# A change to a kernel

A Trainium2 kernel in Tile. Each change is traced through the code before it is run; then its result is given, and at the end why.

## The inputs

From the reference program:

~~~python
D_MODEL = 2048
BATCH = 1
SEQ = 256
DEPTH = 1
S5_WIDTH = D_MODEL // 4
S5_GROUP = 16
S5_GROUPS = S5_WIDTH // S5_GROUP
S5_STATE = 64
LRU_WIDTH = 3 * D_MODEL // 4
LRU_HEADS = 12
LRU_HEAD_DIM = LRU_WIDTH // LRU_HEADS
CONV_WIDTH = 4
LRU_C = 8.0
IN_COLS = S5_WIDTH + 2 * LRU_WIDTH + 2 * D_MODEL
MOE_GROUPS = 4
EXPERTS_PER_GROUP = 8
N_EXPERTS = MOE_GROUPS * EXPERTS_PER_GROUP
TOP_K = 2
EXPERT_FF = D_MODEL // 8
NORM_EPS = 1e-6
kernel_name = 'hybrid_s5_rglru_hmoe_block'
~~~

The reference program's inputs, by name, type and shape:

~~~text
x: float32 [1, 256, 2048]
norm_mix_w: float32 [1, 2048]
w_in: float32 [1, 2048, 7680]
b_gate: float32 [1, 4096]
s5_lam_re: float32 [1, 32, 64]
s5_lam_im: float32 [1, 32, 64]
s5_log_step: float32 [1, 32]
s5_b_re: float32 [1, 32, 64, 16]
s5_b_im: float32 [1, 32, 64, 16]
s5_c_re: float32 [1, 32, 16, 64]
s5_c_im: float32 [1, 32, 16, 64]
s5_d: float32 [1, 512]
s5_w_glu: float32 [1, 512, 512]
s5_b_glu: float32 [1, 512]
lru_conv_w: float32 [1, 4, 1536]
lru_conv_b: float32 [1, 1536]
lru_w_a: float32 [1, 12, 128, 128]
lru_b_a: float32 [1, 1536]
lru_w_x: float32 [1, 12, 128, 128]
lru_b_x: float32 [1, 1536]
lru_lambda: float32 [1, 1536]
w_proj_s5: float32 [1, 512, 2048]
w_proj_lru: float32 [1, 1536, 2048]
w_out: float32 [1, 2048, 2048]
norm_ffn_w: float32 [1, 2048]
w_router_group: float32 [1, 2048, 4]
b_router_group: float32 [1, 4]
w_router_expert: float32 [1, 2048, 32]
b_router_expert: float32 [1, 32]
w_e_gate: float32 [1, 32, 2048, 256]
w_e_up: float32 [1, 32, 2048, 256]
w_e_down: float32 [1, 32, 256, 2048]
norm_final_w: float32 [2048]
~~~

## The kernel

This version passes the check below. Parts that the changes do not touch are left out, as marked.

~~~python
import math
from contextlib import ExitStack
import concourse.bass as bass
import concourse.tile as tile
from concourse import mybir
from concourse.masks import make_identity
from concourse._compat import with_exitstack
F32 = mybir.dt.float32
F32R = mybir.dt.float32r
I32 = mybir.dt.int32
AF = mybir.ActivationFunctionType
ALU = mybir.AluOpType
AX = mybir.AxisListType
PSUM = bass.MemoryType.PSUM
DRAM = bass.MemoryType.DRAM
P = 128
T = 256
D = 2048
KD = 16
HEADS = 12
# ... lines 21 to 25 left out
C_NMIX, C_BGATE, C_S5D, C_BGLU, C_CONVW, C_CONVB, C_BA, C_BX, C_LAM, C_NFFN, C_LRE, C_LIM, C_LST, C_END = (
    0, 16, 48, 52, 56, 104, 116, 128, 140, 152, 168, 184, 200, 216)
@with_exitstack
def block_kernel(
    ctx: ExitStack,
    tc: tile.TileContext,
    x: bass.AP,
    prm_d: bass.AP,
    s5bc_d: bass.AP,
    wr_d: bass.AP,
    br_d: bass.AP,
    wfin_d: bass.AP,
    w_in: bass.AP,
    w_ax: bass.AP,
    w_glu: bass.AP,
    w_ps5: bass.AP,
    w_plru: bass.AP,
    w_out: bass.AP,
    w_exp: bass.AP,
    out: bass.AP,
):
    nc = tc.nc
    V, A, G, PE = nc.vector, nc.scalar, nc.gpsimd, nc.tensor
    AHEAD = 4000
    const = ctx.enter_context(tc.tile_pool(name="const", bufs=1))
    units = ctx.enter_context(tc.tile_pool(name="units", bufs=1))
    psum = ctx.enter_context(tc.tile_pool(name="psum", bufs=1, space=PSUM))
    dram = ctx.enter_context(tc.tile_pool(name="dram", bufs=1, space=DRAM))
    x1_d = dram.tile([T, D], F32, name="x1_d")
    uid = [0]
    def nm(s):
        uid[0] += 1
        return f"{s}_{uid[0]}"
    def acc_bank():
        return psum.tile([P, 512], F32, tag="acc", bufs=4, name=nm("acc"))
    def mid_bank():
        return psum.tile([P, 512], F32, tag="mid", bufs=2, name=nm("mid"))
    def aux_bank():
        return psum.tile([P, 512], F32, tag="aux", bufs=2, name=nm("aux"))
    ident = const.tile([P, P], F32, name="ident")
    make_identity(nc, ident)
# ... lines 67 to 71 left out
    def split(src, n, pool=units):
        hi = pool.tile([P, 1024], F32R, tag="whi", bufs=4, name=nm("whi"))
        lo = pool.tile([P, 1024], F32R, tag="wlo", bufs=4, name=nm("wlo"))
        with tc.high_priority(AHEAD):
            A.activation(hi[:, :n], src, AF.Copy)
            V.tensor_tensor(lo[:, :n], src, hi[:, :n].bitcast(F32), op=ALU.subtract)
        return hi, lo
    def mm3(ps, whi, wlo, ahi, alo, first, last):
        PE.matmul(ps, whi, ahi, start=first, stop=False)
        PE.matmul(ps, whi, alo, start=False, stop=False)
        PE.matmul(ps, wlo, ahi, start=False, stop=last)
    def mm3w(ps, ahi, alo, whi, wlo, first, last):
        PE.matmul(ps, ahi, whi, start=first, stop=False)
        PE.matmul(ps, alo, whi, start=False, stop=False)
        PE.matmul(ps, ahi, wlo, start=False, stop=last)
    def rsqrt_small(pool, v, n, tag):
        r = pool.tile([P, n], F32, name=nm(tag))
        t = pool.tile([P, n], F32, name=nm(tag))
        G.tensor_tensor(r, v, mhalf[:, :n], op=ALU.pow)
        V.tensor_tensor(t, r, r, op=ALU.mult)
        V.tensor_tensor(t, t, v, op=ALU.mult)
        V.tensor_scalar(t, t, -0.5, 1.5, op0=ALU.mult, op1=ALU.add)
        V.tensor_tensor(r, r, t, op=ALU.mult)
        return r
    left = ExitStack()
    right = ExitStack()
    brp = left.enter_context(tc.tile_pool(name="brp", bufs=1, reuse_waits="tile"))
    mraw = left.enter_context(tc.tile_pool(name="mraw", bufs=1, reuse_waits="tile"))
    hp = right.enter_context(tc.tile_pool(name="hp", bufs=1, side="right", reuse_waits="tile"))
    tb_ = right.enter_context(tc.tile_pool(name="tb_", bufs=1, side="right", reuse_waits="tile"))
    br_hi = brp.tile([P, KD, T], F32R, name="br_hi")
    br_lo = brp.tile([P, KD, T], F32R, name="br_lo")
    hT_hi = hp.tile([P, KD, T], F32R, name="hT_hi")
    hT_lo = hp.tile([P, KD, T], F32R, name="hT_lo")
    part = hp.tile([P, KD, T], F32, name="part")
    def load_unit(src, n):
        raw = mraw.tile([P, 2048], F32, tag="raw", bufs=3, name=nm("raw"))
        with tc.high_priority(AHEAD):
            nc.sync.dma_start(raw[:, :n], src)
        return raw
    with tc.tile_pool(name="xp", bufs=1, side="right", reuse_waits="tile") as xp:
        xt = xp.tile([P, 2, D], F32, name="xt")
        sq = xp.tile([P, D], F32, name="sq")
# ... lines 115 to 119 left out
        for h in range(2):
            A.activation(sq, xt[:, h, :], AF.Square, accum_out=ss[:, h:h + 1])
            vv = xp.tile([P, 1], F32, name=nm("vv"))
            V.tensor_scalar(vv, ss[:, h:h + 1], 1.0 / D, EPS, op0=ALU.mult, op1=ALU.add)
            r = rsqrt_small(xp, vv, 1, "rs")
            V.tensor_scalar(xt[:, h, :], xt[:, h, :], r, None, op0=ALU.mult)
        for k2 in range(KD // 2):
            ps = acc_bank()
            for kk in range(2):
                k = 2 * k2 + kk
                for h in range(2):
                    PE.transpose(ps[:, kk * T + h * P: kk * T + (h + 1) * P], xt[:, h, k * P:(k + 1) * P], ident)
                src = ps[:, kk * T:(kk + 1) * T]
                A.activation(hT_hi[:, k, :], src, AF.Copy, scale=col(C_NMIX, k))
                V.scalar_tensor_tensor(hT_lo[:, k, :], src, col(C_NMIX, k), hT_hi[:, k, :].bitcast(F32),
                                       op0=ALU.mult, op1=ALU.subtract)
    wks = ExitStack()
    wk = wks.enter_context(tc.tile_pool(name="wk", bufs=1, side="right", reuse_waits="tile"))
    half_b = tb_.tile([P, C_LAM - C_BGATE], F32, name="half_b")
    V.tensor_scalar(half_b, prm[:, C_BGATE:C_LAM], 0.5, None, op0=ALU.mult)
    def hcol(c, i=0):
        c = c - C_BGATE
        return half_b[:, c + i:c + i + 1]
    def exp_parts(z, n, tag):
# ... lines 144 to 146 left out
        V.tensor_scalar(kf, zc, math.log2(math.e), MAGIC, op0=ALU.mult, op1=ALU.add)
        V.tensor_scalar(kf, kf, MAGIC, None, op0=ALU.subtract)
# ... lines 149 to 154 left out
        V.tensor_scalar(ei, kf, 127.0, None, op0=ALU.add)
        V.tensor_scalar(eo, ei, 23, None, op0=ALU.logical_shift_left)
# ... lines 157 to 163 left out
    V.scalar_tensor_tensor(ex, q0, 1.0, E0, op0=ALU.add, op1=ALU.mult)
# ... lines 165 to 169 left out
    V.tensor_scalar(lw, ey, 2.0, None, op0=ALU.add)
    V.reciprocal(lw, lw)
    V.tensor_tensor(lw, lw, ey, op=ALU.mult)
    V.tensor_tensor(lw2, lw, lw, op=ALU.mult)
# ... lines 174 to 176 left out
    V.scalar_tensor_tensor(sp, sp, 2.0, lw, op0=ALU.add, op1=ALU.mult)
    nl = wk.tile([P, 12], F32, name="nl")
    V.tensor_scalar(nl, prm[:, C_LAM:C_LAM + 12], -1.0, 0.0, op0=ALU.mult, op1=ALU.max)
    V.tensor_tensor(sp, sp, nl, op=ALU.add)
    sp2 = tb_.tile([P, 12], F32, name="sp2")
    sp4n = tb_.tile([P, 12], F32, name="sp4n")
    V.tensor_scalar(sp2, sp, 2.0, None, op0=ALU.mult)
# ... lines 184 to 187 left out
    V.tensor_tensor(zr, lre, step, op=ALU.mult)
    V.tensor_tensor(th, lim, step, op=ALU.mult)
    E1, q1 = exp_parts(zr, 16, "e1")
    rho, rm1 = tb_.tile([P, 16], F32, name="rho"), t16("rm1")
    V.scalar_tensor_tensor(rho, q1, 1.0, E1, op0=ALU.add, op1=ALU.mult)
    V.tensor_tensor(rm1, q1, E1, op=ALU.mult)
# ... lines 194 to 196 left out
    V.tensor_scalar(kt, kt, MAGIC, None, op0=ALU.subtract)
# ... lines 198 to 200 left out
    V.tensor_scalar(hx, hx, 0.5, None, op0=ALU.mult)
    V.tensor_tensor(y2, hx, hx, op=ALU.mult)
# ... lines 203 to 208 left out
    V.scalar_tensor_tensor(sn, sn, 1.0, hx, op0=ALU.add, op1=ALU.mult)
    V.tensor_scalar(cs, cs, 1.0, None, op0=ALU.add)
# ... lines 211 to 217 left out
    V.tensor_tensor(omc, sn, sn, op=ALU.mult)
    V.tensor_scalar(omc, omc, 2.0, None, op0=ALU.mult)
    V.tensor_scalar(loc_c[:, :, 1], omc, -1.0, 1.0, op0=ALU.mult, op1=ALU.add)
    V.scalar_tensor_tensor(loc_s[:, :, 1], sn, 2.0, cs, op0=ALU.mult, op1=ALU.mult)
    V.tensor_tensor(nre, rho, omc, op=ALU.mult)
    V.tensor_tensor(nre, rm1, nre, op=ALU.subtract)
    V.tensor_tensor(nim, rho, loc_s[:, :, 1], op=ALU.mult)
    V.tensor_tensor(den, lre, lre, op=ALU.mult)
    V.tensor_tensor(ta, lim, lim, op=ALU.mult)
    V.tensor_tensor(den, den, ta, op=ALU.add)
    V.reciprocal(den, den)
    V.tensor_tensor(ta, nre, lre, op=ALU.mult)
    V.tensor_tensor(tb, nim, lim, op=ALU.mult)
    V.tensor_tensor(ta, ta, tb, op=ALU.add)
    V.tensor_tensor(cre, ta, den, op=ALU.mult)
    V.tensor_tensor(ta, nim, lre, op=ALU.mult)
    V.tensor_tensor(tb, nre, lim, op=ALU.mult)
    V.tensor_tensor(ta, ta, tb, op=ALU.subtract)
    V.tensor_tensor(cim, ta, den, op=ALU.mult)
    bt = tb_.tile([P, 4, 2, P], F32, name="bt")
    cp = tb_.tile([P, 16, 2, 32], F32, name="cp")
    if True:
# ... lines 240 to 242 left out
        G.memset(bpad, 0.0)
        G.memset(cp, 0.0)
        b1 = wk.tile([P, 16, 16], F32, name="b1")
        b2 = wk.tile([P, 16, 16], F32, name="b2")
        creb = cre[:, :, None].to_broadcast([P, 16, 16])
        cimb = cim[:, :, None].to_broadcast([P, 16, 16])
        for ri in range(2):
            V.tensor_tensor(b1, s5bc[:, ri], creb, op=ALU.mult)
            V.tensor_tensor(b2, s5bc[:, 1 - ri], cimb, op=ALU.mult)
            for j in range(2):
                pr = slice(64 * j, 64 * j + 64)
                V.tensor_tensor(bpad[pr, ri, :, 16 * j:16 * j + 16], b1[pr], b2[pr],
                                op=ALU.subtract if ri == 0 else ALU.add)
                V.tensor_scalar(cp[pr, :, ri, 16 * j:16 * j + 16], s5bc[pr, 2 + ri],
                                1.0 if ri == 0 else -1.0, None, op0=ALU.mult)
        for c in range(4):
            ps = aux_bank()
            for ri in range(2):
                PE.transpose(ps[:, ri * P:(ri + 1) * P],
                             bpad[:, ri, 4 * c:4 * c + 4, :].rearrange("p s i -> p (s i)"), ident)
            A.activation(bt[:, c], ps[:, :2 * P].rearrange("p (r n) -> p r n", r=2), AF.Copy)
    pt1 = wk.tile([P, 16, 8], F32, name="pt1")
    pt2 = wk.tile([P, 16, 8], F32, name="pt2")
    def powers(tc_, ts_):
# ... lines 267 to 269 left out
        while n < 16:
            bc = tc_[:, :, n:n + 1].to_broadcast([P, 16, n])
            bs = ts_[:, :, n:n + 1].to_broadcast([P, 16, n])
            ac, as_ = tc_[:, :, 1:n + 1], ts_[:, :, 1:n + 1]
            oc, os_ = tc_[:, :, n + 1:2 * n + 1], ts_[:, :, n + 1:2 * n + 1]
            p1, p2 = pt1[:, :, :n], pt2[:, :, :n]
            V.tensor_tensor(p1, ac, bc, op=ALU.mult)
            V.tensor_tensor(p2, as_, bs, op=ALU.mult)
            V.tensor_tensor(oc, p1, p2, op=ALU.subtract)
            V.tensor_tensor(p1, ac, bs, op=ALU.mult)
            V.tensor_tensor(p2, as_, bc, op=ALU.mult)
# ... lines 281 to 287 left out
    V.tensor_tensor(rho16, rho, rho, op=ALU.mult)
    for _ in range(3):
        V.tensor_tensor(rho16, rho16, rho16, op=ALU.mult)
    d_loc = tb_.tile([P, 16, 16], F32, name="d_loc")
    d_blk = tb_.tile([P, 16, 16], F32, name="d_blk")
    V.tensor_copy(d_loc, rho[:, :, None].to_broadcast([P, 16, 16]))
    V.tensor_copy(d_blk, rho16[:, :, None].to_broadcast([P, 16, 16]))
    V.memset(d_loc[:, :, 0], 0.0)
    V.memset(d_blk[:, :, 0], 0.0)
    wks.close()
    mps = ExitStack()
    mp = mps.enter_context(tc.tile_pool(name="mp", bufs=1, side="right", reuse_waits="tile"))
    def in_unit(u):
        raw = load_unit(w_in[u], 2048)
        ps = acc_bank()[:, :T]
        for hf in range(2):
            hi, lo = split(raw[:, hf * 1024:(hf + 1) * 1024], 1024)
            for kk in range(8):
                k = hf * 8 + kk
                cs_ = slice(kk * P, (kk + 1) * P)
                mm3(ps, hi[:, cs_], lo[:, cs_], hT_hi[:, k, :], hT_lo[:, k, :], k == 0, k == KD - 1)
        return ps
    uT = tb_.tile([P, 4, T], F32, name="uT")
    def s5_chunk(c):
        yps[c] = aux_bank()
        SB = 2
        for sb in range(4 // SB):
            bz = mp.tile([P, 2, SB, T], F32, tag="bz", bufs=2, name=nm("bz"))
            gz = mp.tile([P, 2, SB, T], F32, tag="gz", bufs=2, name=nm("gz"))
            s0 = 4 * c + sb * SB
            for i in range(SB):
                s = s0 + i
                q = s % 4
                rows = slice(32 * q, 32 * q + 32)
                ps = mid_bank()
                for ri in range(2):
                    PE.matmul(ps[:, ri * T:(ri + 1) * T], bt[rows, c, ri, :], uT[rows, c, :], start=True, stop=True,
                              tile_position=(32 * q, 0))
                p3 = ps.rearrange("p (r j t) -> p r j t", r=2, t=16)
                lc = loc_c[:, s, None, 0:16].to_broadcast([P, 16, 16])
                ls = loc_s[:, s, None, 0:16].to_broadcast([P, 16, 16])
                tt = mp.tile([P, 2, T], F32, tag="st", bufs=3, name=nm("st"))
# ... lines 330 to 336 left out
                V.tensor_tensor(bz[:, 1, i, :], bz[:, 1, i, :], tt[:, 1], op=ALU.subtract)
            d3 = mp.tile([P, SB * T], F32, tag="d3", bufs=2, name=nm("d3"))
            A.activation(d3.rearrange("p (s j t) -> p s j t", s=SB, t=16),
                         d_loc[:, s0:s0 + SB, None, :].to_broadcast([P, SB, 16, 16]), AF.Copy)
# ... lines 341 to 344 left out
                    V.tensor_tensor_scan(gz[:, ri].rearrange("p s t -> p (s t)"), d3,
                                         bz[:, ri].rearrange("p s t -> p (s t)"), 0.0, op0=ALU.mult, op1=ALU.add)
            scan()
            w = lambda: mp.tile([P, SB, 16], F32, tag="cw", bufs=8, name=nm("cw"))
            bc, bs = blk_c[:, s0:s0 + SB, 0:16], blk_s[:, s0:s0 + SB, 0:16]
            gr, gi = gz4[:, 0, :, :, 15], gz4[:, 1, :, :, 15]
            t1, t2, yr, yi, vr, vi = w(), w(), w(), w(), w(), w()
            V.tensor_tensor(yr, gr, bc, op=ALU.mult)
            V.tensor_tensor(t1, gi, bs, op=ALU.mult)
            V.tensor_tensor(yi, gi, bc, op=ALU.mult)
            V.tensor_tensor(t2, gr, bs, op=ALU.mult)
            V.tensor_tensor(yr, yr, t1, op=ALU.add)
            V.tensor_tensor(yi, yi, t2, op=ALU.subtract)
            fl = lambda t: t.rearrange("p s j -> p (s j)")
            db = fl(d_blk[:, s0:s0 + SB, :])
            V.tensor_tensor_scan(fl(vr), db, fl(yr), 0.0, op0=ALU.mult, op1=ALU.add)
            V.tensor_tensor_scan(fl(vi), db, fl(yi), 0.0, op0=ALU.mult, op1=ALU.add)
            bc, bs = blk_c[:, s0:s0 + SB, 1:16], blk_s[:, s0:s0 + SB, 1:16]
            v_r, v_i = vr[:, :, 0:15], vi[:, :, 0:15]
            t1, t2, yr, yi = w(), w(), w(), w()
            t1, t2, yr, yi = t1[:, :, 0:15], t2[:, :, 0:15], yr[:, :, 0:15], yi[:, :, 0:15]
            V.tensor_tensor(yr, v_r, bc, op=ALU.mult)
            V.tensor_tensor(t1, v_i, bs, op=ALU.mult)
            V.tensor_tensor(yi, v_i, bc, op=ALU.mult)
            V.tensor_tensor(t2, v_r, bs, op=ALU.mult)
            V.tensor_tensor(yr, yr, t1, op=ALU.subtract)
            V.tensor_tensor(yi, yi, t2, op=ALU.add)
            rb = rho[:, s0:s0 + SB, None].to_broadcast([P, SB, 15])
            V.tensor_tensor(yr, yr, rb, op=ALU.mult)
            V.tensor_tensor(yi, yi, rb, op=ALU.mult)
            V.tensor_tensor(bz4[:, 0, :, 1:16, 0], bz4[:, 0, :, 1:16, 0], yr, op=ALU.add)
            V.tensor_tensor(bz4[:, 1, :, 1:16, 0], bz4[:, 1, :, 1:16, 0], yi, op=ALU.add)
            scan()
            lc = loc_c[:, s0:s0 + SB, None, 0:16].to_broadcast([P, SB, 16, 16])
            ls = loc_s[:, s0:s0 + SB, None, 0:16].to_broadcast([P, SB, 16, 16])
            tr = mp.tile([P, SB, T], F32, tag="st", bufs=3, name=nm("so"))
            ti = mp.tile([P, SB, T], F32, tag="st", bufs=3, name=nm("so"))
            V.tensor_tensor(tr.rearrange("p s (j t) -> p s j t", t=16), gz4[:, 1], ls, op=ALU.mult)
            V.tensor_tensor(ti.rearrange("p s (j t) -> p s j t", t=16), gz4[:, 0], ls, op=ALU.mult)
            V.tensor_tensor(bz4[:, 0], gz4[:, 0], lc, op=ALU.mult)
            V.tensor_tensor(bz4[:, 1], gz4[:, 1], lc, op=ALU.mult)
            V.tensor_tensor(bz[:, 0], bz[:, 0], tr, op=ALU.subtract)
            V.tensor_tensor(bz[:, 1], bz[:, 1], ti, op=ALU.add)
            for i in range(SB):
                s = s0 + i
                q = s % 4
                for ri in range(2):
                    PE.matmul(yps[c][32 * q:32 * q + 32, :T], cp[:, s, ri, :], bz[:, ri, i, :],
                              start=(ri == 0), stop=(ri == 1), tile_position=(0, 32 * q))
        V.scalar_tensor_tensor(uT[:, c, :], uT[:, c, :], col(C_S5D, c), yps[c][:, :T], op0=ALU.mult, op1=ALU.add)
    yps = {}
    for c in range(4):
        ps = in_unit(c)
        with tc.high_priority(AHEAD):
            A.activation(uT[:, c, :], ps, AF.Copy)
    s5_chunk(0)
    for h in range(HEADS):
        ps = in_unit(16 + h)
# ... lines 403 to 410 stand in the diff
            for k in range(3):
                n = T - 3 + k
                V.scalar_tensor_tensor(xc[:, 3 - k:], ps_in[:, :n], col(C_CONVW, 12 * k + h), xc[:, 3 - k:],
                                       op0=ALU.mult, op1=ALU.add)
        xh, xl = lt("xh", dt=F32R), lt("xl", dt=F32R)
        A.activation(xh, xc, AF.Copy)
        V.tensor_tensor(xl, xc, xh.bitcast(F32), op=ALU.subtract)
        ps = mid_bank()
        for w in range(2):
            cs_ = slice(off + w * P, off + (w + 1) * P)
            mm3(ps[:, w * T:(w + 1) * T], whi[:, cs_], wlo[:, cs_], xh, xl, True, True)
        tr, ti = lt("tr", bufs=3), lt("ti", bufs=3)
        A.activation(tr, ps[:, :T], AF.Tanh, bias=hcol(C_BA, h), scale=0.5)
        A.activation(ti, ps[:, T:], AF.Tanh, bias=hcol(C_BX, h), scale=0.5)
        p_, a_ = lt("p", bufs=3), lt("a", bufs=3)
        A.activation(p_, tr, AF.Tanh, bias=sp2[:, h:h + 1], scale=sp2[:, h:h + 1])
# ... lines 427 to 433 stand in the diff
        A.activation(p_, p_, AF.Sqrt, scale=0.25)
        A.activation(a_, t_, AF.Copy, bias=1.0)
        V.scalar_tensor_tensor(p_, t_, 2.0, p_, op0=ALU.add, op1=ALU.mult)
        V.memset(p_[:, 0:1], 0.5)
        V.scalar_tensor_tensor(ti, ti, 1.0, xc, op0=ALU.add, op1=ALU.mult)
        V.tensor_tensor(ti, ti, p_, op=ALU.mult)
        V.tensor_tensor_scan(tr, a_, ti, 0.0, op0=ALU.mult, op1=ALU.add)
        V.tensor_tensor(tr, tr, part[:, 4 + h, :], op=ALU.mult)
        A.activation(br_hi[:, 4 + h, :], tr, AF.Copy)
        V.tensor_tensor(br_lo[:, 4 + h, :], tr, br_hi[:, 4 + h, :].bitcast(F32), op=ALU.subtract)
    def gate_lru(d):
        ps = in_unit(44 + d)
        with tc.high_priority(AHEAD):
            A.activation(part[:, d, :], ps, AF.Tanh, bias=hcol(C_BGATE, 16 + d), scale=0.5)
    for h4 in range(3):
        wax = None
        for i2 in range(2):
            st = []
            for i in (2 * i2, 2 * i2 + 1):
                ps = in_unit(4 + 4 * h4 + i)
                if wax is None:
                    raw = load_unit(w_ax[h4], 1024)
                    wax = split(raw[:, :1024], 1024)
                st.append(lru_head(4 * h4 + i, ps, *wax, 256 * i))
# ... lines 458 to 463 stand in the diff
    s5_chunk(3)
    for d in range(KD):
        raw = load_unit(w_plru[d], 1536)
        ps = acc_bank()[:, :T]
        for hf in range(2):
            hi, lo = split(raw[:, hf * 768:(hf + 1) * 768], 768)
            for kk in range(6):
                k = hf * 6 + kk
# ... lines 472 to 477 stand in the diff
    A.activation(y_hi, uT, AF.Copy)
    V.tensor_tensor(y_lo, uT, y_hi.bitcast(F32), op=ALU.subtract)
    raw = load_unit(w_glu, 2048)
    for hf in range(2):
        hi, lo = split(raw[:, hf * 1024:(hf + 1) * 1024], 1024)
        for oo in range(2):
            o = 2 * hf + oo
            ps = acc_bank()[:, :T]
            for k in range(4):
                cs_ = slice((oo * 4 + k) * P, (oo * 4 + k + 1) * P)
                mm3(ps, hi[:, cs_], lo[:, cs_], y_hi[:, k, :], y_lo[:, k, :], k == 0, k == 3)
            tg = hp.tile([P, T], F32, tag="tg", bufs=2, name=nm("tg"))
            A.activation(tg, ps, AF.Tanh, bias=hcol(C_BGLU, o), scale=0.5)
# ... lines 491 to 505 stand in the diff
            for dd in range(2):
                d = 4 * d4 + 2 * hf + dd
                ps = acc_bank()[:, :T]
# ... lines 509 to 579 stand in the diff
    G.affine_select(tri, ones, pattern=[[1, P]], compare_op=ALU.is_gt, fill=0.0, base=0, channel_multiplier=-1)
    val = mo.tile([P, 2, 10], F32, name="val")
    for h in range(2):
        G.iota(val[:, h, 0:1], [[1, 1]], base=1 + h * P, channel_multiplier=1, allow_small_or_imprecise_dtypes=True)
    ssum = mo.tile([P, 2], F32, name="ssum")
    V.tensor_reduce(ssum, ss1, axis=AX.X, op=ALU.add)
# ... lines 586 to 600 stand in the diff
        m = mo.tile([P, 2], F32, name=nm(tag + "m"))
        V.tensor_reduce(m, src, axis=AX.X, op=ALU.max)
        eq = mo.tile([P, 2, n], F32, name=nm(tag + "e"))
        V.tensor_tensor(eq, src, bc(m, n), op=ALU.is_equal)
        io = iota[:, None, :].to_broadcast([P, 2, n])
# ... lines 606 to 614 stand in the diff
    pps = aux_bank()
# ... lines 616 to 686 stand in the diff
                    k = 4 * k4 + kk
                    PE.transpose(pt[:, kk * P:(kk + 1) * P], xg[g][:, k * P:(k + 1) * P], ident)
                wv = prm[:, C_NFFN + 4 * k4:C_NFFN + 4 * k4 + 4, None].to_broadcast([P, 4, P])
                xw = mo.tile([P, 4, P], F32, tag="xw", bufs=2, name=nm("xw"))
                V.tensor_tensor(xw, pt.rearrange("p (k s) -> p k s", k=4), wv, op=ALU.mult)
                ks = slice(4 * k4, 4 * k4 + 4)
                A.activation(xgh[g][:, ks, :], xw, AF.Copy)
                V.tensor_tensor(xgl[g][:, ks, :], xw, xgh[g][:, ks, :].bitcast(F32), op=ALU.subtract)
        acts = {}
        def gate_up(e, mid=None):
# ... lines 697 to 703 stand in the diff
                        k = 8 * pt_ + 2 * qq + kk
                        cs_ = slice(kk * 512, (kk + 1) * 512)
# ... lines 706 to 714 stand in the diff
        def turn_act(e):
# ... lines 716 to 723 stand in the diff
        og = {}
        def down(e):
            g, j = e // 8, e % 8
# ... lines 727 to 733 stand in the diff
                fs = slice(f * P, (f + 1) * P)
                for nn in range(2):
                    cs_ = slice(nn * 512, (nn + 1) * 512)
                    mm3w(og[g][2 * n2 + nn], ah[:, fs], al[:, fs], hi[:, cs_], lo[:, cs_],
                         j == 0 and f == 0, j == 7 and f == 1)
        def finish(g):
            st = mo.tile([P, 4], F32, tag="st4", bufs=2, name=nm("st4"))
            for nb in range(4):
                ns = slice(nb * 512, (nb + 1) * 512)
                V.tensor_tensor(xg[g][:, ns], og[g][nb], xg[g][:, ns], op=ALU.add)
                A.activation(og[g][nb], xg[g][:, ns], AF.Square, accum_out=st[:, nb:nb + 1])
            s1 = mo.tile([P, 1], F32, tag="s1", bufs=2, name=nm("s1"))
# ... lines 746 to 757 stand in the diff
                gate_up(e, (lambda: turn_act(e - 1)) if e else None)
                if e % 8 == 6 and e < 24:
                    turn(e // 8 + 1)
            else:
                turn_act(e - 1)
            if e:
                down(e - 1)
                if e % 8 == 0:
                    finish(e // 8 - 1)
    moe_pass(0)
    big = nc.values_load(cnti[0:1, 0:1], min_val=0, max_val=T)
    with tc.If(big > P):
        moe_pass(1)
def _layout(i):
    import numpy as np
    c = np.ascontiguousarray
    def cols(a):
        return np.asarray(a).reshape(-1, P).T
    def st(a):
        return np.asarray(a).reshape(16, 2, 64).transpose(1, 2, 0).reshape(P, 16)
    a = {k: np.asarray(v) for k, v in i.items()}
    prm = np.concatenate([
        cols(a["norm_mix_w"][0]), cols(a["b_gate"][0]), cols(a["s5_d"][0]), cols(a["s5_b_glu"][0]),
        cols(a["lru_conv_w"][0]), cols(a["lru_conv_b"][0]), cols(a["lru_b_a"][0]), cols(a["lru_b_x"][0]),
        cols(a["lru_lambda"][0]), cols(a["norm_ffn_w"][0]),
        st(a["s5_lam_re"][0]), st(a["s5_lam_im"][0]),
        st(np.broadcast_to(a["s5_log_step"][0][:, None], (32, 64))),
    ], axis=1)
    bre, bim = (a[n][0].reshape(16, 2, 64, 16).transpose(1, 2, 0, 3).reshape(P, 256) for n in ("s5_b_re", "s5_b_im"))
    cre, cim = (a[n][0].reshape(16, 2, 16, 64).transpose(1, 3, 0, 2).reshape(P, 256) for n in ("s5_c_re", "s5_c_im"))
    s5bc = np.concatenate([bre, bim, cre, cim], axis=1).reshape(P, 4, 16, 16)
    wr = np.concatenate([a["w_router_group"][0], a["w_router_expert"][0]], axis=1)
    wr = wr.reshape(KD, P, 36).transpose(1, 0, 2)
    br = np.concatenate([a["b_router_group"][0], a["b_router_expert"][0]])[None, :]
    w_in = a["w_in"][0].reshape(KD, P, 60, P).transpose(2, 1, 0, 3).reshape(60, P, 2048)
    w_ax = np.stack([a["lru_w_a"][0], a["lru_w_x"][0]], axis=1)
    w_ax = w_ax.reshape(3, 4, 2, P, P).transpose(0, 3, 1, 2, 4).reshape(3, P, 1024)
    w_glu = a["s5_w_glu"][0].reshape(4, P, 4, P).transpose(1, 2, 0, 3).reshape(P, 2048)
    w_ps5 = a["w_proj_s5"][0].reshape(4, P, 4, 4, P).transpose(2, 1, 3, 0, 4).reshape(4, P, 2048)
    w_plru = a["w_proj_lru"][0].reshape(HEADS, P, KD, P).transpose(2, 1, 0, 3).reshape(KD, P, 1536)
    w_out = a["w_out"][0].reshape(4, 4, P, 4, 512).transpose(3, 0, 2, 1, 4).reshape(4, 4, P, 2048)
    gu = np.concatenate([a["w_e_gate"][0], a["w_e_up"][0]], axis=2)
    gu = gu.reshape(32, KD, P, 512).transpose(0, 2, 1, 3).reshape(32, P, KD * 512)
    dn = a["w_e_down"][0].reshape(32, 2, P, D).transpose(0, 2, 1, 3).reshape(32, P, 2 * D)
    w_exp = np.concatenate([gu, dn], axis=2)
    arrays = [a["x"][0], prm, s5bc, wr, br, a["norm_final_w"][None, :], w_in, w_ax, w_glu, w_ps5, w_plru, w_out, w_exp]
    return [c(v) for v in arrays]
_NAMES = ["x", "prm", "s5bc", "wr", "br", "wfin", "w_in", "w_ax", "w_glu", "w_ps5", "w_plru", "w_out", "w_exp"]
def build(nc, laid):
    args = [nc.dram_tensor(f"in_{n}_dram", v.shape, mybir.dt.from_np(v.dtype), kind="ExternalInput").ap()
            for n, v in zip(_NAMES, laid)]
    args.append(nc.dram_tensor("out_0_dram", (T, D), F32, kind="ExternalOutput").ap())
    with tile.TileContext(nc, schedule_with_timeline_sim=True) as tc:
        block_kernel(tc, *args)
def kernel(**inputs):
    import concourse.bacc as _bacc
    from concourse.bass_utils import run_bass_kernel_spmd as _run
# ... lines 815 to 818 left out
    return r.results[0]["out_0_dram"].reshape(1, T, D)
~~~

## The check

Each version is built for the chip and then run in the instruction-level simulator with its race detector on. The run must end, and the outputs must be finite and agree with the reference within bounds. A version can fail by a data race, a semaphore race, a deadlock, NaN or inf, wrong values, a read of memory that it has not written, or a refusal by the build. The simulator fills memory that was never written with NaN and refuses most reads of bytes that still belong to an earlier tile. Tile gives a tile its slot at its first write; tiles of one tag take their slots in the order in which the code first writes them, while other ready work may be reordered; a deadlock over slots is found when the kernel is built.

## Change 1, to the kernel above

~~~diff
--- before.py
+++ after.py
@@ -403,8 +403,10 @@
         with tc.high_priority(AHEAD):
             A.activation(part[:, 4 + h, :], ps, AF.Gelu_apprx_tanh)
     s5_chunk(1)
+    lps_ = ExitStack()
+    lp = lps_.enter_context(tc.tile_pool(name="lp", bufs=1, reuse_waits="tile"))
     def lru_head(h, ps_in, whi, wlo, off):
-        lt = lambda tag, n=T, dt=F32, bufs=1: mp.tile([P, n], dt, tag=tag, bufs=bufs, name=nm(tag))
+        lt = lambda tag, n=T, dt=F32, bufs=1: lp.tile([P, n], dt, tag=tag, bufs=bufs, name=nm(tag))
         xc = lt("xc", bufs=3)
         with tc.high_priority(AHEAD):
             A.activation(xc, ps_in, AF.Identity, bias=col(C_CONVB, h), scale=col(C_CONVW, 36 + h))
@@ -427,7 +429,7 @@
         A.activation(a_, tr, AF.Exp, bias=sp4n[:, h:h + 1], scale=sp4n[:, h:h + 1])
         return ti, tr, p_, a_, xc
     def lru_tail(h, ti, tr, p_, a_, xc):
-        lt = lambda tag, n=T, dt=F32, bufs=1: mp.tile([P, n], dt, tag=tag, bufs=bufs, name=nm(tag))
+        lt = lambda tag, n=T, dt=F32, bufs=1: lp.tile([P, n], dt, tag=tag, bufs=bufs, name=nm(tag))
         t_ = lt("t")
         V.scalar_tensor_tensor(t_, a_, 1.0, p_, op0=ALU.add, op1=ALU.mult)
         V.scalar_tensor_tensor(t_, t_, -2.0, p_, op0=ALU.add, op1=ALU.mult)
@@ -458,6 +460,10 @@
             for i in range(2):
                 lru_tail(4 * h4 + 2 * i2 + i, *st[i])
                 gate_lru(4 * h4 + 2 * i2 + i)
+    lps_.close()
+    gsp_ = ExitStack()
+    gsp = gsp_.enter_context(tc.tile_pool(name="gsp", bufs=1, reuse_waits="tile"))
+    gs5 = gsp.tile([P, KD, T], F32, name="gs5")
     s5_chunk(2)
     for d in range(HEADS, KD):
         gate_lru(d)
@@ -472,6 +478,10 @@
                 cs_ = slice(kk * P, (kk + 1) * P)
                 mm3(ps, hi[:, cs_], lo[:, cs_], br_hi[:, 4 + k, :], br_lo[:, 4 + k, :], k == 0, k == HEADS - 1)
         V.scalar_tensor_tensor(part[:, d, :], part[:, d, :], 1.0, ps, op0=ALU.add, op1=ALU.mult)
+    for d in range(KD):
+        ps = in_unit(28 + d)
+        with tc.high_priority(AHEAD):
+            A.activation(gs5[:, d, :], ps, AF.Tanh, bias=hcol(C_BGATE, d), scale=0.5)
     y_hi = mp.tile([P, 4, T], F32R, tag="bz", bufs=2, name="y_hi")
     y_lo = mp.tile([P, 4, T], F32R, tag="gz", bufs=2, name="y_lo")
     A.activation(uT, uT, AF.Gelu_apprx_tanh)
@@ -491,15 +501,15 @@
             V.scalar_tensor_tensor(tg, tg, 1.0, uT[:, o, :], op0=ALU.add, op1=ALU.mult)
             A.activation(br_hi[:, o, :], tg, AF.Copy, scale=0.5)
             V.scalar_tensor_tensor(br_lo[:, o, :], tg, 0.5, br_hi[:, o, :].bitcast(F32), op0=ALU.mult, op1=ALU.subtract)
-    mps.close()
-    mxp = left.enter_context(tc.tile_pool(name="mxp", bufs=1, reuse_waits="tile"))
-    mx_hi = mxp.tile([P, 4, T], F32R, name="mx_hi")
-    mx_lo = mxp.tile([P, 4, T], F32R, name="mx_lo")
     def mg(d):
-        if d < HEADS:
-            return br_hi[:, 4 + d, :], br_lo[:, 4 + d, :]
-        return mx_hi[:, d - HEADS, :], mx_lo[:, d - HEADS, :]
-    for d4 in range(4):
+        d = 4 + d if d < HEADS else d - HEADS
+        return br_hi[:, d, :], br_lo[:, d, :]
+    def merge(d):
+        mh, ml = mg(d)
+        v = part[:, d, :]
+        A.activation(mh, v, AF.Copy, scale=0.5)
+        V.scalar_tensor_tensor(ml, v, 0.5, mh.bitcast(F32), op0=ALU.mult, op1=ALU.subtract)
+    for d4 in (3, 0, 1, 2):
         raw = load_unit(w_ps5[d4], 2048)
         for hf in range(2):
             hi, lo = split(raw[:, hf * 1024:(hf + 1) * 1024], 1024)
@@ -509,71 +519,77 @@
                 for k in range(4):
                     cs_ = slice((dd * 4 + k) * P, (dd * 4 + k + 1) * P)
                     mm3(ps, hi[:, cs_], lo[:, cs_], br_hi[:, k, :], br_lo[:, k, :], k == 0, k == 3)
-                pg = in_unit(28 + d)
                 tg = hp.tile([P, T], F32, tag="tg", bufs=2, name=nm("tg"))
-                A.activation(tg, pg, AF.Tanh, bias=hcol(C_BGATE, d), scale=0.5)
-                V.scalar_tensor_tensor(tg, tg, 1.0, ps, op0=ALU.add, op1=ALU.mult)
-                V.tensor_tensor(tg, tg, part[:, d, :], op=ALU.add)
-                mh, ml = mg(d)
-                A.activation(mh, tg, AF.Copy, scale=0.5)
-                V.scalar_tensor_tensor(ml, tg, 0.5, mh.bitcast(F32), op0=ALU.mult, op1=ALU.subtract)
+                V.scalar_tensor_tensor(tg, gs5[:, d, :], 1.0, ps, op0=ALU.add, op1=ALU.mult)
+                V.tensor_tensor(part[:, d, :], tg, part[:, d, :], op=ALU.add)
+                if d < HEADS:
+                    merge(d)
+    for d in range(HEADS, KD):
+        merge(d)
+    mps.close()
+    gsp_.close()
     right.close()
     eraw = ctx.enter_context(tc.tile_pool(name="eraw", bufs=1, side="right", reuse_waits="tile"))
-    rp = ExitStack()
-    rt = rp.enter_context(tc.tile_pool(name="rt", bufs=1, side="right", reuse_waits="tile"))
-    EB = 4
-    def load_exp(e, part_):
-        raw = eraw.tile([P, 4096], F32, tag="eraw", bufs=EB, name=nm("eraw"))
-        with tc.high_priority(AHEAD):
-            nc.sync.dma_start(raw, w_exp[e][:, part_ * 4096:(part_ + 1) * 4096])
+    pre = ExitStack()
+    pre1 = pre.enter_context(tc.tile_pool(name="pre1", bufs=1, side="right", reuse_waits="tile"))
+    rt = pre.enter_context(tc.tile_pool(name="rt", bufs=1, side="right", reuse_waits="tile"))
+    ahead = []
+    ahead += [(eraw, "eraw", 4)] * 4 + [(pre1, "pre1", 1)]
+    def load_exp(e, j, q, pieces=1):
+        pool, tag, bufs = ahead.pop(0) if ahead and q == 0 else (eraw, "eraw", 4)
+        raw = pool.tile([P, 4096], F32, tag=tag, bufs=bufs, name=nm("eraw"))
+        n = 4096 // pieces
+        for i in range(pieces):
+            nc.sync.dma_start(raw[:, i * n:(i + 1) * n], w_exp[e][:, j * 4096 + i * n:j * 4096 + (i + 1) * n])
         return raw
     x1 = rt.tile([P, 2, D], F32, name="x1")
-    for h in range(2):
-        nc.sync.dma_start(x1[:, h, :], x[h * P:(h + 1) * P, :])
     wr = rt.tile([P, KD, 36], F32, name="wr")
-    nc.sync.dma_start(wr, wr_d)
+    rbias = rt.tile([P, 36], F32, name="rbias")
+    with tc.high_priority(AHEAD):
+        for h in range(2):
+            nc.sync.dma_start(x1[:, h, :], x[h * P:(h + 1) * P, :])
+        nc.gpsimd.dma_start(wr, wr_d)
+        nc.gpsimd.dma_start(rbias, br_d.to_broadcast([P, 36]))
     V.tensor_tensor(wr, wr, prm[:, C_NFFN:C_NFFN + KD, None].to_broadcast([P, KD, 36]), op=ALU.mult)
-    rbias = rt.tile([P, 36], F32, name="rbias")
-    nc.sync.dma_start(rbias, br_d.to_broadcast([P, 36]))
     ss1 = rt.tile([P, 2, 4], F32, name="ss1")
-    lgT = mid_bank()
+    lgp = [mid_bank() for _ in range(2)]
     for nb in range(4):
         ps = [acc_bank() for _ in range(2)]
         for kg in range(4):
             raw = load_unit(w_out[nb, kg], 2048)
             for hf in range(2):
                 hi, lo = split(raw[:, hf * 1024:(hf + 1) * 1024], 1024)
-                for kk in range(2):
-                    k = 4 * kg + 2 * hf + kk
-                    cs_ = slice(kk * 512, (kk + 1) * 512)
-                    mh, ml = mg(k)
-                    for h in range(2):
+                for h in range(2):
+                    for kk in range(2):
+                        k = 4 * kg + 2 * hf + kk
+                        cs_ = slice(kk * 512, (kk + 1) * 512)
+                        mh, ml = mg(k)
                         ts_ = slice(h * P, (h + 1) * P)
                         mm3w(ps[h], mh[:, ts_], ml[:, ts_], hi[:, cs_], lo[:, cs_], k == 0, k == KD - 1)
         ns = slice(nb * 512, (nb + 1) * 512)
-        xT = rt.tile([P, 4, T], F32, tag="xT", bufs=2, name=nm("xT"))
-        for h in range(2):
-            V.tensor_tensor(x1[:, h, ns], ps[h], x1[:, h, ns], op=ALU.add)
-            sqt = rt.tile([P, 512], F32, tag="sqt", bufs=2, name=nm("sqt"))
-            A.activation(sqt, x1[:, h, ns], AF.Square, accum_out=ss1[:, h, nb:nb + 1])
-            nc.sync.dma_start(x1_d[h * P:(h + 1) * P, ns], x1[:, h, ns])
-            pt = aux_bank()
-            for kk in range(4):
-                PE.transpose(pt[:, kk * P:(kk + 1) * P], x1[:, h, nb * 512 + kk * P: nb * 512 + (kk + 1) * P], ident)
-            V.tensor_copy(xT[:, :, h * P:(h + 1) * P], pt.rearrange("p (k t) -> p k t", k=4))
-        for kk in range(4):
-            k = 4 * nb + kk
-            PE.matmul(lgT[:36, :T], wr[:, k, :], xT[:, kk, :], start=(k == 0), stop=(k == KD - 1))
+        with tc.high_priority(2 * AHEAD if nb == 3 else 0):
+            for h in range(2):
+                V.tensor_tensor(x1[:, h, ns], ps[h], x1[:, h, ns], op=ALU.add)
+                pt = aux_bank()
+                for kk in range(4):
+                    PE.transpose(pt[:, kk * P:(kk + 1) * P], x1[:, h, nb * 512 + kk * P: nb * 512 + (kk + 1) * P], ident)
+                xT = rt.tile([P, 4, P], F32, tag="xT", bufs=2, name=nm("xT"))
+                V.tensor_copy(xT, pt.rearrange("p (k t) -> p k t", k=4))
+                A.activation(ps[h], x1[:, h, ns], AF.Square, accum_out=ss1[:, h, nb:nb + 1])
+                nc.gpsimd.dma_start(x1_d[h * P:(h + 1) * P, ns], x1[:, h, ns])
+                for kk in range(4):
+                    k = 4 * nb + kk
+                    PE.matmul(lgp[h][:, :36], xT[:, kk, :], wr[:, k, :], start=(k == 0), stop=(k == KD - 1))
     left.close()
     mo = ctx.enter_context(tc.tile_pool(name="mo", bufs=1, reuse_waits="tile"))
-    wfin = mo.tile([P, D], F32, name="wfin")
-    nc.gpsimd.dma_start(wfin, wfin_d.to_broadcast([P, D]))
+    pre2 = pre.enter_context(tc.tile_pool(name="pre2", bufs=1, reuse_waits="tile"))
+    ahead += [(pre2, "pre2", 2)] * 2
+    urgent = ExitStack()
+    urgent.enter_context(tc.high_priority(2 * AHEAD))
     iota4 = mo.tile([P, 4], F32, name="iota4")
     G.iota(iota4, [[1, 4]], base=-64, channel_multiplier=0, allow_small_or_imprecise_dtypes=True)
     iota8 = mo.tile([P, 8], F32, name="iota8")
     G.iota(iota8, [[1, 8]], base=-64, channel_multiplier=0, allow_small_or_imprecise_dtypes=True)
-    iotag = mo.tile([P, 4, P], F32, name="iotag")
-    G.iota(iotag, [[256, 4], [1, P]], base=-64 * 256, channel_multiplier=0, allow_small_or_imprecise_dtypes=True)
     ones = mo.tile([P, P], F32, name="ones")
     V.memset(ones, 1.0)
     tri = mo.tile([P, P], F32, name="tri")
@@ -586,15 +602,9 @@
     V.tensor_scalar(ssum, ssum, 1.0 / D, EPS, op0=ALU.mult, op1=ALU.add)
     rstd = rsqrt_small(mo, ssum, 2, "rr")
     V.tensor_copy(val[:, :, 1], rstd)
-    lgs = mo.tile([36, T], F32, name="lgs")
-    A.activation(lgs, lgT[:36, :T], AF.Copy)
-    lps = aux_bank()
     lg = mo.tile([P, 2, 36], F32, name="lg")
     for h in range(2):
-        PE.transpose(lps[:, h * 36:(h + 1) * 36], lgs[:, h * P:(h + 1) * P], ident[:36, :36])
-    for h in range(2):
-        V.scalar_tensor_tensor(lg[:, h, :], lps[:, h * 36:(h + 1) * 36], rstd[:, h:h + 1], rbias,
-                               op0=ALU.mult, op1=ALU.add)
+        V.scalar_tensor_tensor(lg[:, h, :], lgp[h][:, :36], rstd[:, h:h + 1], rbias, op0=ALU.mult, op1=ALU.add)
     def bc(ap2, n):
         return ap2[:, :, None].to_broadcast([P, 2, n])
     def first_max(src, n, iota, tag):
@@ -606,9 +616,8 @@
         V.scalar_tensor_tensor(eq, eq, -64.0, io, op0=ALU.mult, op1=ALU.add)
         ix = mo.tile([P, 2], F32, name=nm(tag + "i"))
         V.tensor_reduce(ix, eq, axis=AX.X, op=ALU.min)
-        V.tensor_scalar(ix, ix, 64.0, None, op0=ALU.add)
         oh = mo.tile([P, 2, n], F32, name=nm(tag + "o"))
-        V.tensor_tensor(oh, io, bc(ix, n), op=ALU.is_equal)
+        V.scalar_tensor_tensor(oh, io, -64.0, bc(ix, n), op0=ALU.add, op1=ALU.is_equal)
         return m, ix, oh
     gl = lg[:, :, 0:4]
     gmax, gidx, goh = first_max(gl, 4, iota4, "g")
@@ -616,71 +625,89 @@
     PE.matmul(pps[:, 0:4], tri, goh[:, 0, :], start=True, stop=True)
     PE.matmul(pps[:, 4:8], tri, goh[:, 1, :], start=True, stop=False)
     PE.matmul(pps[:, 4:8], ones, goh[:, 0, :], start=False, stop=True)
-    PE.matmul(pps[:, 8:12], ones, goh[:, 0, :], start=True, stop=False)
-    PE.matmul(pps[:, 8:12], ones, goh[:, 1, :], start=False, stop=True)
-    ge = mo.tile([P, 2, 4], F32, name="ge")
-    V.tensor_tensor(ge, gl, bc(gmax, 4), op=ALU.subtract)
-    A.activation(ge, ge, AF.Exp)
-    gtop = mo.tile([P, 2], F32, name="gtop")
-    V.tensor_reduce(gtop, ge, axis=AX.X, op=ALU.add)
-    V.reciprocal(gtop, gtop)
-    es4 = mo.tile([P, 2, 4, 8], F32, name="es4")
-    V.tensor_tensor(es4, lg[:, :, 4:36].rearrange("p h (g e) -> p h g e", g=4),
-                    goh[:, :, :, None].to_broadcast([P, 2, 4, 8]), op=ALU.mult)
-    es = mo.tile([P, 2, 8], F32, name="es")
-    V.tensor_reduce(es, es4.rearrange("p h g e -> p h e g"), axis=AX.X, op=ALU.add)
-    m1, _, oh1 = first_max(es, 8, iota8, "x")
-    V.scalar_tensor_tensor(es, oh1, -1e30, es, op0=ALU.mult, op1=ALU.add)
-    m2, _, oh2 = first_max(es, 8, iota8, "y")
-    dd = mo.tile([P, 2], F32, name="dd")
-    V.tensor_tensor(dd, m2, m1, op=ALU.subtract)
-    A.activation(dd, dd, AF.Exp)
-    w1 = mo.tile([P, 2], F32, name="w1")
-    V.tensor_scalar(w1, dd, 1.0, None, op0=ALU.add)
-    V.reciprocal(w1, w1)
-    V.tensor_tensor(w1, w1, gtop, op=ALU.mult)
-    V.tensor_tensor(dd, dd, w1, op=ALU.mult)
-    V.tensor_tensor(oh1, oh1, bc(w1, 8), op=ALU.mult)
-    V.tensor_tensor(oh2, oh2, bc(dd, 8), op=ALU.mult)
-    V.tensor_tensor(val[:, :, 2:10], oh1, oh2, op=ALU.add)
     posw = mo.tile([P, 2, 4], F32, name="posw")
     V.tensor_tensor(posw, goh, pps[:, 0:8].rearrange("p (h g) -> p h g", h=2), op=ALU.mult)
     key = mo.tile([P, 2], F32, name="key")
     V.tensor_reduce(key, posw, axis=AX.X, op=ALU.add)
     V.scalar_tensor_tensor(key, gidx, 256.0, key, op0=ALU.mult, op1=ALU.add)
-    cnt = mo.tile([P, 1], F32, name="cnt")
-    V.tensor_reduce(cnt, pps[:, 8:12], axis=AX.X, op=ALU.max)
+    urgent.close()
+    def experts_weights():
+        ge = mo.tile([P, 2, 4], F32, name="ge")
+        V.tensor_tensor(ge, gl, bc(gmax, 4), op=ALU.subtract)
+        A.activation(ge, ge, AF.Exp)
+        gtop = mo.tile([P, 2], F32, name="gtop")
+        V.tensor_reduce(gtop, ge, axis=AX.X, op=ALU.add)
+        V.reciprocal(gtop, gtop)
+        es4 = mo.tile([P, 2, 4, 8], F32, name="es4")
+        V.tensor_tensor(es4, lg[:, :, 4:36].rearrange("p h (g e) -> p h g e", g=4),
+                        goh[:, :, :, None].to_broadcast([P, 2, 4, 8]), op=ALU.mult)
+        es = mo.tile([P, 2, 8], F32, name="es")
+        V.tensor_reduce(es, es4.rearrange("p h g e -> p h e g"), axis=AX.X, op=ALU.add)
+        m1, _, oh1 = first_max(es, 8, iota8, "x")
+        V.scalar_tensor_tensor(es, oh1, -1e30, es, op0=ALU.mult, op1=ALU.add)
+        m2, _, oh2 = first_max(es, 8, iota8, "y")
+        dd = mo.tile([P, 2], F32, name="dd")
+        V.tensor_tensor(dd, m2, m1, op=ALU.subtract)
+        A.activation(dd, dd, AF.Exp)
+        w1 = mo.tile([P, 2], F32, name="w1")
+        V.tensor_scalar(w1, dd, 1.0, None, op0=ALU.add)
+        V.reciprocal(w1, w1)
+        V.tensor_tensor(w1, w1, gtop, op=ALU.mult)
+        V.tensor_tensor(dd, dd, w1, op=ALU.mult)
+        V.tensor_tensor(oh1, oh1, bc(w1, 8), op=ALU.mult)
+        V.tensor_tensor(oh2, oh2, bc(dd, 8), op=ALU.mult)
+        V.tensor_tensor(val[:, :, 2:10], oh1, oh2, op=ALU.add)
     cnti = mo.tile([P, 1], I32, name="cnti")
-    V.tensor_copy(cnti, cnt)
-    rp.close()
+    def group_sizes():
+        cps = aux_bank()
+        PE.matmul(cps[:, 0:4], ones, goh[:, 0, :], start=True, stop=False)
+        PE.matmul(cps[:, 0:4], ones, goh[:, 1, :], start=False, stop=True)
+        cnt = mo.tile([P, 1], F32, name="cnt")
+        V.tensor_reduce(cnt, cps[:, 0:4], axis=AX.X, op=ALU.max)
+        V.tensor_copy(cnti, cnt)
+    second = {}
     def moe_pass(q):
-        sel = mo.tile([P, 2, 512], F32, tag="sel", bufs=1, name=nm("sel"))
-        for h in range(2):
-            V.tensor_scalar(sel[:, h, :], iotag.rearrange("p g s -> p (g s)"), 128.0 * q, key[:, h:h + 1],
-                            op0=ALU.add, op1=ALU.is_equal)
-        sps = aux_bank()
-        for g in range(4):
-            for h in range(2):
-                PE.matmul(sps[:, g * 10:(g + 1) * 10], sel[:, h, g * P:(g + 1) * P], val[:, h, :],
-                          start=(h == 0), stop=(h == 1))
+        iotag = mo.tile([P, 4, P], F32, tag="xw", bufs=2, name=nm("iotag"))
+        G.iota(iotag, [[256, 4], [1, P]], base=128 * q - 128 * 256, channel_multiplier=0,
+               allow_small_or_imprecise_dtypes=True)
+        sel = mo.tile([P, 2, 4, P], F32, tag="sel", bufs=1, name=nm("sel"))
         sl = mo.tile([P, 4, 10], F32, tag="sl", name=nm("sl"))
-        V.tensor_copy(sl, sps[:, :40].rearrange("p (g c) -> p g c", g=4))
         gi = mo.tile([P, 4], I32, tag="gi", name=nm("gi"))
         si = mo.tile([P, 4], I32, tag="si", name=nm("si"))
         tm = mo.tile([P, 4], F32, tag="tm", name=nm("tm"))
-        V.tensor_scalar(gi, sl[:, :, 0], -1.0, 0.0, op0=ALU.add, op1=ALU.max)
-        V.tensor_scalar(tm, sl[:, :, 0], 0.0, 4096.0, op0=ALU.is_equal, op1=ALU.mult)
-        V.scalar_tensor_tensor(si, sl[:, :, 0], -1.0, tm, op0=ALU.add, op1=ALU.add)
         rc = mo.tile([P, 4, 8], F32, tag="rc", name=nm("rc"))
-        V.tensor_tensor(rc, sl[:, :, 2:10], sl[:, :, 1:2].to_broadcast([P, 4, 8]), op=ALU.mult)
+        def places(gs):
+            n = len(gs)
+            g0 = gs[0]
+            for h in range(2):
+                V.tensor_scalar(sel[:, h, g0:g0 + n, :], iotag[:, g0:g0 + n, :], key[:, h:h + 1], None,
+                                op0=ALU.is_equal)
+            sps = aux_bank()
+            for g in gs:
+                for h in range(2):
+                    PE.matmul(sps[:, 2 * g:2 * g + 2], sel[:, h, g, :], val[:, h, 0:2], start=(h == 0), stop=(h == 1))
+            sv = sps[:, 0:8].rearrange("p (g c) -> p g c", c=2)[:, g0:g0 + n, :]
+            V.tensor_scalar(gi[:, g0:g0 + n], sv[:, :, 0], -1.0, 0.0, op0=ALU.add, op1=ALU.max)
+            V.tensor_copy(sl[:, g0:g0 + n, 0:2], sv)
+        def weights():
+            sps = aux_bank()
+            for g in range(4):
+                for h in range(2):
+                    PE.matmul(sps[:, 8 * g:8 * g + 8], sel[:, h, g, :], val[:, h, 2:10], start=(h == 0), stop=(h == 1))
+            V.tensor_copy(sl[:, :, 2:10], sps[:, :32].rearrange("p (g c) -> p g c", g=4))
+            V.tensor_scalar(tm, sl[:, :, 0], 0.0, 4096.0, op0=ALU.is_equal, op1=ALU.mult)
+            V.scalar_tensor_tensor(si, sl[:, :, 0], -1.0, tm, op0=ALU.add, op1=ALU.add)
+            V.tensor_tensor(rc, sl[:, :, 2:10], sl[:, :, 1:2].to_broadcast([P, 4, 8]), op=ALU.mult)
         xg, xgh, xgl = {}, {}, {}
+        def pool_of(g):
+            return mo if g % 2 == 0 else second["pool"]
         def gather(g):
-            xg[g] = mo.tile([P, D], F32, tag="xg", bufs=2, name=nm("xg"))
+            xg[g] = pool_of(g).tile([P, D], F32, tag="xg", name=nm("xg"))
             G.indirect_dma_start(out=xg[g], out_offset=None, in_=x1_d,
                                  in_offset=bass.IndirectOffsetOnAxis(ap=gi[:, g:g + 1], axis=0))
         def turn(g):
-            xgh[g] = mo.tile([P, KD, P], F32R, tag="xgh", bufs=2, name=nm("xgh"))
-            xgl[g] = mo.tile([P, KD, P], F32R, tag="xgl", bufs=2, name=nm("xgl"))
+            xgh[g] = pool_of(g).tile([P, KD, P], F32R, tag="xgh", name=nm("xgh"))
+            xgl[g] = pool_of(g).tile([P, KD, P], F32R, tag="xgl", name=nm("xgl"))
             for k4 in range(4):
                 pt = aux_bank()
                 for kk in range(4):
@@ -697,7 +724,7 @@
             g = e // 8
             ps = mid_bank()
             for pt_ in range(2):
-                raw = load_exp(e, pt_)
+                raw = load_exp(e, pt_, q)
                 for qq in range(4):
                     hi, lo = split(raw[:, qq * 1024:(qq + 1) * 1024], 1024)
                     for kk in range(2):
@@ -706,9 +733,9 @@
                         mm3w(ps, xgh[g][:, k, :], xgl[g][:, k, :], hi[:, cs_], lo[:, cs_], k == 0, k == KD - 1)
                 if pt_ == 0 and mid is not None:
                     mid()
-            sg = mo.tile([P, 256], F32, tag="sg", bufs=2, name=nm("sg"))
+            sg = mo.tile([P, 256], F32, tag="sg", bufs=1, name=nm("sg"))
             A.activation(sg, ps[:, 0:256], AF.Silu, scale=sl[:, g, 1:2])
-            ac = mo.tile([P, 256], F32, tag="ac", bufs=2, name=nm("ac"))
+            ac = mo.tile([P, 256], F32, tag="ac", bufs=1, name=nm("ac"))
             V.scalar_tensor_tensor(ac, ps[:, 256:512], rc[:, g, e % 8:e % 8 + 1], sg, op0=ALU.mult, op1=ALU.mult)
             acts[e] = ac
         aT = {}
@@ -716,8 +743,8 @@
             pt = aux_bank()
             for f in range(2):
                 PE.transpose(pt[:, f * P:(f + 1) * P], acts[e][:, f * P:(f + 1) * P], ident)
-            ah = mo.tile([P, 256], F32R, tag="ah", bufs=2, name=nm("ah"))
-            al = mo.tile([P, 256], F32R, tag="al", bufs=2, name=nm("al"))
+            ah = mo.tile([P, 256], F32R, tag="ah", bufs=1, name=nm("ah"))
+            al = mo.tile([P, 256], F32R, tag="al", bufs=1, name=nm("al"))
             A.activation(ah, pt[:, :256], AF.Copy)
             V.tensor_tensor(al, pt[:, :256], ah.bitcast(F32), op=ALU.subtract)
             aT[e] = (ah, al)
@@ -727,7 +754,7 @@
             if j == 0:
                 og[g] = [acc_bank() for _ in range(4)]
             ah, al = aT[e]
-            raw = load_exp(e, 2)
+            raw = load_exp(e, 2, q, 4 if e == 31 else 1)
             for qq in range(4):
                 f, n2 = qq // 2, qq % 2
                 hi, lo = split(raw[:, qq * 1024:(qq + 1) * 1024], 1024)
@@ -746,12 +773,31 @@
             V.tensor_reduce(s1, st, axis=AX.X, op=ALU.add)
             V.tensor_scalar(s1, s1, 1.0 / D, EPS, op0=ALU.mult, op1=ALU.add)
             r = rsqrt_small(mo, s1, 1, "rf")
-            V.scalar_tensor_tensor(xg[g], xg[g], r, wfin, op0=ALU.mult, op1=ALU.mult)
-            G.indirect_dma_start(out=out, out_offset=bass.IndirectOffsetOnAxis(ap=si[:, g:g + 1], axis=0),
-                                 in_=xg[g], in_offset=None, bounds_check=T - 1, oob_is_err=False)
-        gather(0)
-        turn(0)
+            parts = 2 if g == 3 else 1
+            n = D // parts
+            for i in range(parts):
+                ns = slice(i * n, (i + 1) * n)
+                V.scalar_tensor_tensor(xg[g][:, ns], xg[g][:, ns], r, second["wfin"][:, ns], op0=ALU.mult, op1=ALU.mult)
+                G.indirect_dma_start(out=out, out_offset=bass.IndirectOffsetOnAxis(ap=si[:, g:g + 1], axis=0),
+                                     in_=xg[g][:, ns], in_offset=None, element_offset=i * n,
+                                     bounds_check=T - 1, oob_is_err=False)
+        with tc.high_priority(2 * AHEAD):
+            places([0])
+            gather(0)
+        if q == 0:
+            experts_weights()
+        places([1, 2, 3])
+        weights()
+        if q == 0:
+            group_sizes()
+        with tc.high_priority(2 * AHEAD):
+            turn(0)
         for e in range(33):
+            if e == 3 and q == 0:
+                pre.close()
+                second["pool"] = mo2 = ctx.enter_context(tc.tile_pool(name="mo2", bufs=1, reuse_waits="tile"))
+                second["wfin"] = wfin = mo2.tile([P, D], F32, name="wfin")
+                nc.gpsimd.dma_start(wfin, wfin_d.to_broadcast([P, D]))
             if e < 32:
                 if e % 8 == 4 and e < 24:
                     gather(e // 8 + 1)
~~~

### Trace

**Step 1. Hunks in order.**
- 403/427: the `lt` tiles move from `mp` to a new left pool `lp`.
- 458: `lp` closes and `gsp` opens with `gs5` [P,16,256].
- 472: sixteen `in_unit(28+d)` results go into `gs5`.
- 491: `mxp` is removed, and `mg` maps onto `br_hi/br_lo` 0..15. `merge` is added, with order (3,0,1,2).
- 509: the sum stays in `part`, and late merges cover 12..15. The pool `pre1` and the list `ahead` are new, `load_exp` changes, and `lgp` takes two mid banks. Square writes into `ps[h]`, and `xT` is per half.
- After `left.close()`: `mo`, `pre2`, `urgent`.
- 586/606: logits are token-major, and the index no longer gets +64.
- 616: `experts_weights`, `group_sizes`, `places` and `weights` are new. `iotag` takes tag `xw`, and `xg/xgh/xgl` are split over `mo` and `mo2`.
- 706–727: `sg, ac, ah, al` go to one buffer.
- 746: a two-part scatter for g=3. `pre` closes at e=3, and `mo2` and `wfin` open.

**Step 2. `lp` and `gsp`.** Do any tiles outlive their pool? The last `lru_tail` precedes `lps_.close()`, and `s5_chunk` uses only `mp` tags. `gs5` is last read in the projection loop, before `gsp_.close()`. Tags in `lp`: xc, tr, ti, p, a at three each, plus xh, xl, t, give 18 KiB. They leave `mp` and enter `lp`, so the phase total is unchanged, and `gs5` at 16 KiB is below that.

**Step 3. Merge aliasing.** Could writing `br_hi[:, 0..3]` destroy operands of the projection? Trips: d4=3 computes d=12..15 and only updates `part`. d=0 merges into row 4, and d=11 merges into row 15. The projection reads rows k=0..3 only. Rows 4..15 were read by the earlier `w_plru` loop. `for d in range(HEADS, KD): merge(d)` runs after all projections and fills rows 0..3. Values: (gs5+1)*ps + part, then times 0.5, as before. Names 0..15 are all written before the `w_out` loop reads `mg(k)`.

**Step 4. Space in the `w_out` phase.** units 32768, brp 32768, mraw 24576, eraw 65536, pre1 16384, rt 16384+2304+160+32+4096 = 22976. Sum 195008 plus constants, against about 208 KiB. It fits.

**Step 5. Space with `mo` and `pre2` both live.** units 32768, pre2 32768, eraw 65536, pre1 16384, rt 22976 make 170432.
- Large `mo` tiles: ones and tri 1024, xw 4096, sel 4096, xg/xgh/xgl 24576, sg/ac/ah/al 4096, giving 37888.
- Small tiles at 32-byte padding: lg 288, three `first_max` 512, es4 256, sl 160, rc 128, eight final `rsqrt_small` calls 512, the rest about 800, so about 2656.

The total is 210976, leaving about 1,850 bytes for `const`. Printed or implied there: ident 512, prm 864, and a narrow `mhalf`. That is about 1.4 KiB. Lines 67–71 are left out, so the sum cannot be finished; the visible parts fit narrowly. After e=3, `mo2` needs 24576+8192 = 32768, exactly what `pre2` gave back.

**Step 6. Logits.** `PE.matmul(lgp[h][:, :36], xT[:, kk, :], wr[:, k, :], ...)`: the stationary is [128 features, 128 tokens], the moving [128,36], so the output is token by logit. Start is at k=0 and stop at k=15, each half in its own bank, so the `first_mm` bit clearing of one cannot reach the other. No other `mid_bank()` is first written between them; `gate_up(0)` takes one after `lg` is read. `V` reads one PSUM input and pointer scalar `rstd`, which is legal.

**Step 7. Square into `ps[h]`.** `V.tensor_tensor(x1..., ps[h], ...)` reads the bank before `A.activation(ps[h], ...)` writes it. The Trainium skill's PSUM page allows a 4-byte ScalarE write there. Tile orders the same-bank pair, and the next owner starts with `start`.

**Step 8. Index arithmetic.** iota4 = j-64. `eq*-64+io` is j-128 at a maximum, and at least -64 elsewhere, so min gives the first maximum as j-128. The new one-hot tests j-64-64 == ix, which is right. key = (g-128)*256+pos. `iotag` = 256g+s+128q-32768, and at equality s = pos-128q. For g=3, q=1 it is -31872+s, exact in fp32. Both sides shifted equally.

**Step 9. `places` and `weights`.** For gs=[0], columns 0:2 are written and read. For [1,2,3], columns 2:8 are. `weights` writes 0:32 and reads 0:32. Each two-matmul group closes before the next starts, so bit clearing harms none. `val[:, h, 0:2]` is written by iota and `rstd` before use, and 2:10 by `experts_weights()` before `weights()`. `sl[:, :, 0]` is complete before `tm` and `si`. Later, `gate_up` reads `sl[:, g, 1:2]`, which `places` wrote.

**Step 10. Slots and a possible cycle.** `iotag` and the `xw` tiles share two slots. `turn(0)` has high priority, and its second `xw` needs one of the two earlier tiles released: the first `xw`, or `iotag`, whose last reader is `places([1,2,3])`. That reader needs only `key` and an aux bank. Aux order follows the code: places, places, weights, group sizes, turn. Nothing earlier waits for `turn(0)`, so no cycle forms.

**Step 11. Single buffers.** In `gate_up(e)`, `mid()` runs `turn_act(e-1)`, reading `ac` of e-1, before `ac` of e is written. `ah/al` of e-1 are read in `down(e-1)`, and rewritten by `turn_act(e)` inside `gate_up(e+1)`. Trip 1: down(0) precedes turn_act(1). At the end, down(30) runs at e=31 and turn_act(31) at e=32. `xg` for g=2 is gathered at e=12, after `finish(0)` at e=8; `xgh` for g=2 is written at e=14, after `gate_up(7)`. g=3 uses `mo2`: gathered at e=20, after `finish(1)` at e=16.

**Step 12. `ahead`.** Loads: e=0 takes two eraw, e=1 two eraw, down(0) pre1, e=2 two pre2. down(1) finds the list empty and takes eraw. Everything in `pre` is issued before `pre.close()` at e=3. `wfin` and `mo2` exist before gather(1) at e=4 and `finish(0)`. Pass 1 finds them already in `second`. `wr, rbias, ss1, x1` have no reader after e=3.

**Step 13. Scatter halves.** For g=3: n=1024, offsets 0 and 1024, row stride from `out` still 2048. Padded rows hold index 4095, above T-1, so they are skipped. The bound concerns the row index; how the builder combines `element_offset` with it is not printed, and the Trainium skill does not say. The form is consistent. The x1_d stores and gathers share a tracked DRAM tile, so Tile puts a completion wait between them, which the DMA page requires.

**Step 14. Weighing.** No ordering or value fault was found. The riskiest new access is the late merge into rows 0..3, closed by its loop standing after all projections. What remains is the roughly half-KiB space margin with unseen constants, and the offset scatter. The forecast is a pass, with a build refusal as the main alternative.

Verdict before the run: it passes the check (chance of passing: 77 in 100).

### Result

The version passed the check.

## Why change 1 passed

A near version produced NaN or inf:

~~~text
output 0 (1, 256, 2048): relative error nan (under 2e-2 is asked for); farthest at (0, 0, 0): nan for 13.771068572998047; 524288 of 524288 elements are not finite
~~~

From that version to this one:

~~~diff
--- before.py
+++ after.py
@@ -669,5 +669,5 @@
     def moe_pass(q):
         iotag = mo.tile([P, 4, P], F32, tag="xw", bufs=2, name=nm("iotag"))
-        G.iota(iotag, [[256, 4], [1, P]], base=128 * q - 64 * 256, channel_multiplier=0,
+        G.iota(iotag, [[256, 4], [1, P]], base=128 * q - 128 * 256, channel_multiplier=0,
                allow_small_or_imprecise_dtypes=True)
         sel = mo.tile([P, 2, 4, P], F32, tag="sel", bufs=1, name=nm("sel"))
~~~

The easiest break is the moved index origin. `first_max` drops `V.tensor_scalar(ix, ix, 64.0, ...)`. For the chosen group j, `ix` is therefore j-128 instead of j-64, and `key` becomes (j-128)*256+pos. Two readers must follow. The one-hot does, with `V.scalar_tensor_tensor(oh, io, -64.0, bc(ix, n), ...)`. The slot table does, with `base=128 * q - 128 * 256`: equality then gives s = pos-128q in the right group.

The near version kept `64 * 256`. At q=0 its table starts at -16384, while the largest possible key is -32768+768+255 = -31745. Nothing matches, so `sel` and `sl[:, :, 0]` are zero, `tm` is 4096 and `si` is 4095. The scatter has `bounds_check=T - 1, oob_is_err=False`, so every row is skipped and `out` keeps the simulator's NaN. The message counts 524288 of 524288 elements, which is 256*2048: the whole output. The deciding rule is the code's own arithmetic; the NaN fill is the checker's.

The trace in hindsight. The forecast was right. Step 8 decided it: it derives j-128, the new one-hot and the -32768 origin, and its value -31872+s for g=3, q=1 recounts correctly. It did not follow a mismatch through `si` to an unwritten output.

The sums 195008, 170432, 37888 and 210976 recount, as does the load order in step 12. Step 5 used an estimate for small tiles and left-out constant lines; the pass settles that the version fits. Step 13 left open how `element_offset` combines with the row bound; the passing output settles this for the simulator only. On a chip, not run.

To carry over. When a change drops a constant offset from an index, recompute every comparison against that index, including iota bases scaled by a stride, and check that the ranges on both sides still meet. If a scatter skips out-of-range rows, a lost match leaves the output unwritten.
